# A change to a kernel

A Trainium2 kernel in raw Bass. Each change is traced through the code before it is run; then its result is given, and at the end why.

## The inputs

From the reference program:

~~~python
D_MODEL = 1024
BATCH = 1
SEQ = 1024
DEPTH = 1
D_MIX = D_MODEL
D_POOL = D_MIX // 2
POOL_WINDOWS = (2, 4, 8, 16)
N_POOL_GROUPS = len(POOL_WINDOWS)
POOL_GROUP = D_POOL // N_POOL_GROUPS
HEAD_DIM = 64
D_ATTN = D_MIX - D_POOL
N_HEADS = D_ATTN // HEAD_DIM
N_KV_HEADS = 2
GQA_GROUP = N_HEADS // N_KV_HEADS
D_KV = N_KV_HEADS * HEAD_DIM
WINDOW = 128
BLOCK = 128
IN_WIDTHS = (D_POOL, D_POOL, D_ATTN, D_KV, D_KV, D_ATTN)
D_IN = sum(IN_WIDTHS)
EPS = 1e-6
NEG_INF = -1e30
CHUNK = 64
Q_BLOCK = 128
H_FOX = 8
H_CHK = 8
W_FOX = H_FOX * HEAD_DIM
W_CHK = H_CHK * HEAD_DIM
LEFT_CHUNKS = 8
MAX_REL = 128
N_REL = 2 * MAX_REL + 1
N_BRANCH = 2
D_FF = 4 * D_MODEL
NEG = -1e30
N_IN = 3 * W_FOX + H_FOX + 3 * W_CHK + N_BRANCH * D_MODEL
SPLITS = tuple(np.cumsum([W_FOX, W_FOX, W_FOX, H_FOX, W_CHK, W_CHK, W_CHK]).tolist())
_drawn_inputs = setup_inputs
def setup_inputs(seed=0):
    out = dict(first_inputs(seed))
    for name, value in second_inputs(seed + 1).items():
        if name != "x":
            out[name + "_2"] = value
    return out
def setup_inputs(seed=0):
    import zlib
    import numpy as np
    out = dict(_drawn_inputs(seed))
    spreads = {}
    factors = {'attn_sinks': 5.432,
     'norm1_2': 8.0,
     'rel_bias_2': 3.264,
     'norm2_2': 3.597,
     'final_norm_2': 2.673}
    for name, (base, spread) in spreads.items():
        noise = np.random.default_rng([zlib.crc32(name.encode()), seed]).standard_normal(out[name].shape)
        drawn = base * np.exp(spread * noise) if base else spread * noise
        out[name] = __import__('jax').numpy.asarray(drawn.astype(out[name].dtype))
    for name, factor in factors.items():
        out[name] = (out[name] * factor).astype(out[name].dtype)
    return out
~~~

## The kernel

This version passes the check below. Parts that the changes do not touch are left out, as marked.

~~~python
import concourse.bass as bass
from concourse import mybir
from contextlib import ExitStack
F32 = mybir.dt.float32
F32R = mybir.dt.float32r
ALU = mybir.AluOpType
ACT = mybir.ActivationFunctionType
EPS = 1e-6
NEG = -1e30
BIG = 3.0e38
H = 512
ROUNDS = 6
# ... lines 13 to 17 left out
        self.stream, self.value, self.cost, self.emit, self.after = stream, value, cost, emit, after
# ... lines 19 to 22 left out
    def __init__(self, plan, engine, name, urgency, unit=1, slack=0):
        self.engine, self.name, self.urgency, self.unit = engine, name, urgency, unit
# ... lines 25 to 39 left out
class Plan:
# ... lines 41 to 56 left out
        users = {}
# ... lines 58 to 70 left out
    def forward(self, ranked):
        queues = {e: [] for e in ("tensor", "vector", "scalar", "gpsimd", "sync")}
        free = dict.fromkeys(queues, 0.0)
        by = {e: [s for s in self.streams if s.engine == e] for e in queues}
        at = {s.name: 0 for s in self.streams}
# ... lines 76 to 131 left out
class Ring:
    def __init__(self, n):
        self.n, self.next, self.users = n, 0, [[] for _ in range(n)]
    def take(self):
        i = self.next % self.n
        self.next += 1
        old, self.users[i] = self.users[i], []
        return i, old
    def free(self, i, *steps):
        self.users[i] = [s for s in steps if s is not None]
# ... lines 142 to 145 left out
def act(n):
    return 95 + 0.83 * n
# ... lines 148 to 155 left out
def two_block_kernel(nc, xt, w1, wo1, w2, wfa, wba, wbb, wo2, wup, wdn, poolw, vec, alibi, relb,
# ... lines 157 to 166 left out
    with ExitStack() as scope:
# ... lines 168 to 185 left out
        cst = sb(scope, "cst", [128, 256])
# ... lines 187 to 225 left out
        tg = sb(scope, "tg", [128, 2, H])
# ... lines 227 to 229 left out
        def ps(name):
            return scope.enter_context(nc.psum_tensor(name, [128, H], F32))
        S = [ps("S%d" % i) for i in range(2)]
        TB = [ps("T%d" % i) for i in range(2)]
        PV = ps("PV")
        DB = [ps("D%d" % i) for i in range(3)] + S
# ... lines 236 to 238 left out
        pe_norm = Stream(P, "tensor", "pe_norm", 0)
# ... lines 240 to 250 left out
        a_ev = Stream(P, "scalar", "act_evac", 3)
# ... lines 252 to 276 left out
        on_pool = [False]
        def split(src, dst_hi, dst_lo, waits, *loads_after, rows=1):
# ... lines 279 to 281 left out
            hi = a_w(act(1024), lambda e: e.copy(dst_hi, Wr[:, r, :]), ld, waits)
            sub = g_w if on_pool[0] else v_w
            lo = sub(pool2(1024) if on_pool[0] else dve_shared(1024), lambda e: e.tensor_tensor(
                dst_lo, Wr[:, r, :], dst_hi.bitcast(F32), ALU.subtract), hi, waits)
            raw_ring.free(r, hi, lo)
            return hi, lo
        def weights(src, rows=1):
            w, old = w_ring.take()
            hi, lo = split(src, Wh[:, w, :], Wl[:, w, :], old, rows=rows)
            return w, hi, lo
        def mm_group(out_ap, terms, waits, cost):
            n = len(terms)
            last = None
            for i in range(0, n, 4):
                part = terms[i:i + 4]
                def emit(e, part=part, i=i):
                    for j, (st, mv, _) in enumerate(part):
                        m = e.matmul(out_ap, st, mv, start=(i + j == 0), stop=(i + j == n - 1))
                    return m
                need = [s for t in part for s in t[2]]
                last = pe(cost * len(part), emit, waits if i == 0 else None, need)
            return last
        def product(wslot, hi, lo, kcount, koff, mh, ml, ready, n=H):
            d, old = d_ring.take()
# ... lines 306 to 311 left out
            return d, mm_group(DB[d][:, 0:n], terms, old, 227 * n // H)
# ... lines 313 to 326 left out
        def run_jobs(order, evac, keep=()):
            for src, key, halves in order:
                job = kept.pop(key) if key in kept else weights(src)
                if key in keep:
                    kept[key] = job
                for half in halves:
                    d, t = proj(job, half)
                    w_ring.free(job[0], t)
                    for x in later:
                        x[0] -= 1
                    while later and later[0][0] <= 0:
                        later.pop(0)[1]()
                    f = evac(key, half, d, t)
                    if f:
                        later.append(list(f))
        def split_to(hi_ap, lo_ap, src, n, waits, after, pool_lo):
            hi = a_norm(act(n), lambda e: e.copy(hi_ap, src), after, waits)
# ... lines 344 to 346 left out
        c_ld = once("dma_cst", cst[:, :], consts[:, 0:256], 128, urgency=0)
# ... lines 348 to 362 left out
        def square_alone(half, k, src, ready, cs):
            i, old = hb_ring.take()
# ... lines 365 to 367 left out
        def squares(half, k, src, ready, cs=every, add=None):
            part, x, n = acc[:, half, cs], src[:, half, k, cs], cs.stop - cs.start
            if k == 0:
                s = a_sq(act(n), lambda e: e.activation(part, x, ACT.Square), ready, acc_free[half])
            else:
                i, old = hb_ring.take()
                s = a_sq(act(n), lambda e: e.activation(hb[:, i, cs], x, ACT.Square), ready, old)
                s = (add or v_sq)((pool2 if add else dve_shared)(n), lambda e: e.tensor_tensor(
                    part, part, hb[:, i, cs], ALU.add), s, acc_free[half])
                hb_ring.free(i, s)
            acc_free[half] = [s]
        def rstd(half, cs=every, bank=PV, old=None, extra=None, alone=None):
            old = pv_ring.take()[1] if old is None else old
            b0, b1 = cs.start // 128, cs.stop // 128
            ms, rs = ms_t[:, half * 4 + b0:half * 4 + b1], rs_t[:, half * 4 + b0:half * 4 + b1]
            def sums(e, src=acc[:, half, cs], at=0):
                for b in range(b0, b1):
                    m = e.matmul(bank[:, at + b:at + b + 1], src[:, (b - b0) * 128:(b - b0 + 1) * 128], ones[:, 0:1],
                                 start=True, stop=True)
                return m
            a = pe_norm((b1 - b0) * 112 + 350, sums, acc_free[half], old, c_ld)
            b = v_norm(100, lambda e: e.tensor_scalar(ms, bank[:, b0:b1], 1.0 / 1024, EPS, ALU.mult, ALU.add), a)
            if alone:
                x, squared = alone
                a = pe_norm((b1 - b0) * 112 + 350, lambda e: sums(e, x, 4), squared, b)
# ... lines 393 to 400 left out
            f = pe_norm((b1 - b0) * 109, lambda e: spread(e, bank), c)
            if extra:
                f = pe_norm((b1 - b0) * 109, lambda e: spread(e, extra[0]), c, extra[1])
            acc_free[half] = [a]
            return f
        def to_h(half, k, src, gcol, rs, waits):
            i, old = hb_ring.take()
            a = v_norm(dve(H) + 50, lambda e: e.scalar_tensor_tensor(
                hb[:, i, :], src[:, half, k, :], vc[:, gcol + k:gcol + k + 1], PV[:, :], ALU.mult, ALU.mult),
                rs, old, norm_in, loaded)
            hi = a_norm(act(H), lambda e: e.copy(Hh[:, half, k, :], hb[:, i, :]), a, waits)
            lo = v_nlo(dve_shared(H), lambda e: e.tensor_tensor(Hl[:, half, k, :], hb[:, i, :],
                                                          Hh[:, half, k, :].bitcast(F32), ALU.subtract), hi, waits)
# ... lines 414 to 421 left out
        for half in range(2):
# ... lines 423 to 431 left out
        for half in range(2):
# ... lines 433 to 443 left out
            rsb_ready[half] = a_norm(act(H), lambda e, half=half: e.copy(rsb[:, half, :], PV[:, :]), rs)
# ... lines 445 to 448 left out
        def scaled(half, d, t):
            return v_ev(dve(H), lambda e: e.tensor_tensor(DB[d][:, :], DB[d][:, :], rsb[:, half, :], ALU.mult), t,
# ... lines 451 to 453 left out
        def q_evac(QQ, half, d, t, waits):
            cs, bank = cols(half), DB[d]
            h0 = a_ev(act(H), lambda e: e.activation(QQ(0)[0:64, cs], bank[0:64, :], ACT.Copy, scale=0.125), t, waits)
            h1 = a_ev(act(H), lambda e: e.activation(QQ(1)[64:128, cs], bank[64:128, :], ACT.Copy, scale=0.125), t)
# ... lines 458 to 463 left out
        def k_evac(K, kset, half, d, t, waits):
            cs, bank = cols(half), DB[d]
            r = [slice(0, 64), slice(64, 128)]
            for h in range(2):
                hi = a_ev(act(H), lambda e, h=h: e.copy(K[r[h], h, 0, cs], bank[r[h], :]), t, waits)
            ends = [hi]
            for h in range(2):
                lo = v_ev(dve(H), lambda e, h=h: e.tensor_tensor(
                    K[r[h], h, 1, cs], bank[r[h], :], K[r[h], h, 0, cs].bitcast(F32), ALU.subtract), hi)
                ends.append(lo)
                ends.append(dma(d_k[kset][half][h], K[r[1 - h], h, :, cs].bitcast(F32), K[r[h], h, :, cs].bitcast(F32),
                                256, lo, waits))
            d_ring.free(d, lo)
            return ends
        def v_copy(d, t, scale=None):
            if scale is not None:
                a = v_ev(dve(H), lambda e: e.tensor_tensor(vt[:, :], DB[d][:, :], rsb[:, scale, :], ALU.mult), t,
                         rsb_ready[scale], vt_free[0])
            else:
                a = a_ev(act(H), lambda e: e.copy(vt[:, :], DB[d][:, :]), t, vt_free[0])
            d_ring.free(d, a)
            return a
        def v_evac(V, half, ready, waits):
            d, old = d_ring.take()
            def tr(e):
                for b in range(4):
                    m = e.transpose(DB[d][:, b * 128:b * 128 + 128], vt[:, b * 128:b * 128 + 128], ident)
                return m
            t = pe(4 * 109, tr, ready, old)
            vt_free[0] = t
            src = DB[d][:, :].rearrange("p (b h c) -> p b h c", b=4, h=2)
            dst = V[:, :, half * 4:half * 4 + 4, :].rearrange("p h b c -> p b h c")
            hi = a_ev(act(H), lambda e: e.copy(dst[:, :, :, 0:64], src), t, waits)
            lo = v_ev(dve(H), lambda e: e.tensor_tensor(dst[:, :, :, 64:128], src,
                                                        dst[:, :, :, 0:64].bitcast(F32), ALU.subtract), hi, waits)
# ... lines 499 to 508 left out
        def swa_front(qt, b):
# ... lines 510 to 512 left out
            si, sold = s_ring.take()
            pi, pold = spr.take()
# ... lines 515 to 546 left out
        def swa_back(row):
# ... lines 548 to 550 left out
            ti, told = t_ring.take()
            xi, xold = ptr.take()
            lo_col = kbs[0] * 256
            def tr(e):
                for kb in kbs:
                    for hh in range(2):
                        m = e.transpose(TB[ti][:, kb * 256 + hh * 128:kb * 256 + hh * 128 + 128],
                                        SPs[:, pi, hh, kb * 128:kb * 128 + 128], ident)
                return m
            t = pe_tr(109 * 2 * len(kbs), tr, nr, told)
# ... lines 561 to 563 left out
            hi = a_pt(act(n), lambda e: e.copy(ph[:, lo_col:H], TB[ti][:, lo_col:H]), t, xold, norm1_end)
# ... lines 565 to 567 left out
            _, pvold = pv_ring.take()
            def pv(e):
                todo = [(kb, p) for kb in kbs for p in (ph, pl)]
                for i, (kb, p) in enumerate(todo):
                    m = e.matmul(PV[:, 0:256], Vs[:, g, b - 1 + kb, :], p[:, kb * 256:kb * 256 + 256],
# ... lines 573 to 576 left out
            for hh in range(2):
                ct = C[hh * 64:hh * 64 + 64, half, 4 + qt, (b % 4) * 128:(b % 4) * 128 + 128]
                c = a_o(act(128), lambda e, hh=hh, ct=ct: e.copy(ct, PV[64:128, hh * 128:hh * 128 + 128]), p, norm1_end)
            for hh in range(2):
                ct = C[hh * 64:hh * 64 + 64, half, 4 + qt, (b % 4) * 128:(b % 4) * 128 + 128]
                o = v_o(dve(128), lambda e, hh=hh, ct=ct: e.tensor_tensor(
                    ct, PV[0:64, hh * 128:hh * 128 + 128], ct, ALU.add), c)
# ... lines 584 to 590 left out
        tg_ring = Ring(2)
        def silu2(d, t):
            i, old = tg_ring.take()
            a = a_ev(act(H), lambda e: e.activation(tg[:, i, :], DB[d][:, :], ACT.Tanh, scale=0.5), t, old)
            s = v_ev(dve(H), lambda e: e.scalar_tensor_tensor(tg[:, i, :], tg[:, i, :], 1.0, DB[d][:, :],
# ... lines 596 to 602 left out
        def ev1(key, half, d, t):
# ... lines 604 to 616 left out
            elif kind == "ag":
                s, st = silu2(d, t)
                ct = C[:, half, 4 + i, :]
                f = v_ev(dve_shared(H), lambda e: e.scalar_tensor_tensor(ct, ct, 0.5, tg[:, s, :], ALU.mult, ALU.mult),
                         st, o_done[i, half])
                tg_ring.free(s, f)
                c_done[half, 4 + i] = f
            elif kind == "u":
# ... lines 625 to 631 left out
                cp = v_ev(dve(H), lambda e: e.tensor_tensor(into, DB[d][:, :], rsb[:, half, :], ALU.mult), t,
# ... lines 633 to 644 left out
                waits = [last, pb_free[half], attn1_end[-1]]
                if half == 0:
                    m = v_ev(90, lambda e: e.tensor_tensor(pt[:, 0:16], src[:, 16:32], rcp[:, g, :], ALU.mult), waits, rc_ld)
# ... lines 648 to 650 left out
                else:
                    f = v_ev(dve_shared(H), lambda e: e.scalar_tensor_tensor(
                        pt, src[:, 16:528], 1.0 / w, uu[:, 16:528], ALU.mult, ALU.subtract), waits)
# ... lines 654 to 658 left out
        def pool_mix(g, half, s, st):
                m, old = d_ring.take()
                mx = pe(858, lambda e: e.matmul(DB[m][:, :], pwt[:, g * 128:g * 128 + 128], pb[:, half, :],
                                                start=True, stop=True), pooled[g, half], old, pw)
                pb_free[half] = mx
                f = v_ev(dve(H), lambda e: e.scalar_tensor_tensor(
                    C[:, half, g, :], DB[m][:, :], sm[:, 8 + g:9 + g], tg[:, s, :], ALU.mult, ALU.mult),
                    mx, st, hsc, norm1_end)
                d_ring.free(m, f)
                tg_ring.free(s, f)
# ... lines 669 to 672 left out
        both = [0, 1]
# ... lines 674 to 676 left out
        def together(half, *jobs):
            banks_ = [d_ring.take() for _ in jobs]
            for k in range(0, 8, 2):
                for (wh, wl, hi, lo, key), (d, old) in zip(jobs, banks_):
                    for n, (W, X, wr) in enumerate(((wh, Hh, hi), (wh, Hl, hi), (wl, Hh, lo))):
                        def emit(e, k=k, n=n, W=W, X=X, d=d):
                            for j in (k, k + 1):
                                m = e.matmul(DB[d][:, :], W[:, j * 128:j * 128 + 128], X[:, half, j, :],
# ... lines 685 to 688 left out
            for (wh, wl, hi, lo, key), (d, old) in zip(jobs, banks_):
                f = ev1(key, half, d, t)
                if f:
                    later.append(list(f))
# ... lines 693 to 695 left out
        for (n, key), (wh, wl) in zip(first, places):
            resident.append((wh, wl, *split(w1[n], wh, wl, None), key))
# ... lines 698 to 700 left out
        on_pool[0] = True
# ... lines 702 to 720 left out
        run_jobs(J([(10, ("q", 2), both)]), ev1)
        attention1(2)
        run_jobs(J([(11, ("q", 3), both)]), ev1)
        attention1(3)
        run_jobs(J([(14 + i, ("ag", i), both) for i in range(3)]), ev1)
# ... lines 726 to 728 left out
        on_pool[0] = False
        pool_jobs = []
        for g in range(4):
            pool_jobs += [(4 + g, ("pg", g), both), (g, ("u", g), both)]
        run_jobs(J(pool_jobs + [(17, ("ag", 3), both)]), ev1)
# ... lines 734 to 736 left out
        for half in range(2):
# ... lines 738 to 741 left out
        for half in range(2):
# ... lines 743 to 747 left out
        def ev2(n, half, d, t):
            cp = a_ev(act(H), lambda e: e.copy(y[:, half, n, :], DB[d][:, :]), t, h_ready[half][n], h_ready[half][7], h_ready[half][k_order[4]])
# ... lines 750 to 752 left out
        def residual_and_norm(half):
            rs = rstd(half)
            xs = []
            for k in range(8):
                yk, xk = y[:, half, k, :], xb[:, half, k, :]
                a = v_norm(dve(H) + 50, lambda e, k=k, yk=yk: e.scalar_tensor_tensor(
                    yk, yk, vc[:, G_POST + k:G_POST + k + 1], PV[:, :], ALU.mult, ALU.mult), rs, y_ready[half, k])
                b = v_res(dve_shared(H), lambda e, yk=yk, xk=xk: e.tensor_tensor(xk, xk, yk, ALU.add), a, xb_ld[half, k // 2])
                xs.append(b)
# ... lines 762 to 770 left out
        for half in range(2):
            on_pool[0] = False
            run_jobs([(wo1[n], n, [half]) for n in range(8)], ev2)
            if half == 0:
                x1_spill0, _, y0_end = residual_and_norm(0)
        x1_spill1, norm2_end, y_end = residual_and_norm(1)
# ... lines 777 to 783 stand in the diff
        def forget_weights():
            r, rold = raw_ring.take()
            w, wold = w_ring.take()
            ld = dma(d_w[r], Wr[:, r, 0:64], wfa, 32, rold)
            src = Wr[:, r, 0:64].rearrange("p (k c) -> p k c", k=8)
            dst = Wh[:, w, 0:128].rearrange("p (k c) -> p k c", k=8)
            hi = a_w(act(64), lambda e: e.copy(dst[:, :, 0:8], src), ld, wold)
            lo = v_w(dve(64), lambda e: e.tensor_tensor(dst[:, :, 8:16], src, dst[:, :, 0:8].bitcast(F32),
                                                        ALU.subtract), hi)
            raw_ring.free(r, hi, lo)
            return w, dst, lo
        def forget_proj(job, half):
            w, Wf, ready = job
            d, old = d_ring.take()
            terms = [(Wf[:, k, :], Hh[:, half, k, :], h_ready[half][k][0:1] + [ready]) for k in range(8)]
            terms += [(Wf[:, k, :], Hl[:, half, k, :], h_ready[half][k]) for k in range(8)]
# ... lines 800 to 817 stand in the diff
            v = v_res(80, lambda e: e.tensor_tensor(z, fat[:, :, 0:8], fat[:, :, 8:16], ALU.add), cp)
            v = v_res(80, lambda e: e.tensor_tensor(z, z, vc[:, FB:FB + 8].unsqueeze(1).broadcast_to([128, 8, 8]),
                                                   ALU.add), v)
            v = v_res(80, lambda e: e.tensor_scalar(m_, z, 0.0, None, ALU.min), v)
            v = v_res(80, lambda e: e.scalar_tensor_tensor(a_, z, 0.0, m_, ALU.max, ALU.subtract), v)
            a = a_sq(300, lambda e: e.activation(a_, a_, ACT.Exp, scale=-1.0), v)
            v = v_res(80, lambda e: e.tensor_scalar(a_, a_, 1.0, None, ALU.add), a)
            a = a_sq(1600, lambda e: e.activation(a_, a_, ACT.Ln), v)
            v = v_res(80, lambda e: e.tensor_tensor(LL[:, :, :], m_.rearrange("p b h -> p h b"),
                                                   a_.rearrange("p b h -> p h b"), ALU.subtract), a)
            L2 = LL[:, :, :].rearrange("p h b -> p (h b)")
            def cum(e):
                e.matmul(PV[:, 0:64], triu[:, :], L2, start=True, stop=True)
                return e.matmul(PV[:, 64:128], ones, L2, start=True, stop=True)
            t = pe_norm(900, cum, v, cp, tri_ld)
            a = a_sq(act(64), lambda e: e.copy(LL[:, :, :], PV[:, 64:128].rearrange("p (h b) -> p h b", h=8)), t)
            for b in range(1, 7):
                v = v_res(80, lambda e, b=b: e.tensor_tensor(LL[:, :, b], LL[:, :, b - 1], LL[:, :, b], ALU.add), a if b == 1 else v)
            c0 = v_res(100, lambda e: e.tensor_copy(cq[:, :, 0:1], PV[:, 0:64].rearrange("p (h b) -> p h b", h=8)[:, :, 0:1]), v)
            c1 = v_res(100, lambda e: e.tensor_tensor(cq[:, :, 1:8], PV[:, 0:64].rearrange("p (h b) -> p h b", h=8)[:, :, 1:8],
                                                     LL[:, :, 0:7], ALU.add), v)
            t = pe_norm(109, lambda e: e.transpose(PV[0:64, 128:256], cq[:, :, :].rearrange("p h b -> p (h b)"), ident), c1)
            a = a_sq(act(128), lambda e: e.activation(triu[0:64, :], PV[0:64, 128:256], ACT.Copy, scale=-1.0), t)
            pv_ring.free(0, a)
            s = dma(d_s[2], cd, triu[0:64, :], 32, a)
            return c1, s
        slot = []
        for par in range(2):
            slot.append({"QQ": T["QQ%d" % par], "K": T["K%d" % par], "V": T["V%d" % par]})
# ... lines 847 to 849 left out
        cstate = {}
        pair_end = {}
        o_spill = {}
        def head_bias(hd):
            s = hd % 2
            if hd < 8:
                ld = dma(d_nb[s], nb[:, s, :],
                         bass.AP(cd.tensor, hd * 1024, [[0, 128], [1, 1024]]), 512, nb_free[s], cstate["spill"])
# ... lines 858 to 865 left out
        def row_front(hd, qb, bias):
            par, hh = (hd // 2) % 2, hd % 2
            sl = slot[par]
# ... lines 869 to 871 left out
            pi, pold = spr2.take()
# ... lines 873 to 876 left out
            if fox:
                ci = (hd * 8 + qb)
                cap = cq[:, :, :].rearrange("p h b -> p (h b)")[:, ci:ci + 1]
                bb = g_b(pool(nk), lambda e: e.tensor_scalar(buf, nb[:, s, 0:nk], 1.0, cap, ALU.mult, ALU.add),
                         bias, pold, cstate["cq"], x_end)
# ... lines 882 to 896 left out
            for ci_, (a0, a1) in enumerate(chunks):
                si, sold = s_ring.take()
# ... lines 899 to 917 left out
        def pair_back(hd, j, rows):
            par, hh = (hd // 2) % 2, hd % 2
            sl = slot[par]
            q0, q1 = 2 * j, 2 * j + 1
            blocks = []
            for kb in range(rows[0]["k0"], q1 + 1):
                qs = [q for q, r in ((0, rows[0]), (1, rows[1])) if r["k0"] <= kb <= 2 * j + q]
                blocks.append((kb, qs))
            full = [b for b in blocks if len(b[1]) == 2]
            part = [b for b in blocks if len(b[1]) == 1]
            groups, cur, used = [], [], 0
            for b in full + part:
                if used + len(b[1]) > 4:
                    groups.append(cur)
                    cur, used = [], 0
                cur.append(b)
                used += len(b[1])
            groups.append(cur)
            _, pvold = pv_ring.take()
            n_mm = 2 * len(blocks)
            done = 0
            for gi, grp in enumerate(groups):
                ti, told = t_ring.take()
                xi, xold = ptr2.take()
                lay, off = [], 0
                for kb, qs in grp:
                    lay.append((kb, qs, off))
                    off += 128 * len(qs)
                def tr(e, lay=lay, ti=ti):
                    for kb, qs, o in lay:
                        for i, q in enumerate(qs):
                            r = rows[q]
                            c0 = (kb - r["k0"]) * 128
                            m = e.transpose(TB[ti][:, o + i * 128:o + i * 128 + 128],
                                            SP[:, r["pi"], c0:c0 + 128], ident)
                    return m
                t = pe_tr(109 * (off // 128), tr, rows[0]["nr"], rows[1]["nr"], told)
                ph, pl = PTb[:, xi, 0, 0:off], PTb[:, xi, 1, 0:off]
                hi = a_pt(act(off), lambda e, ph=ph, ti=ti, off=off: e.copy(ph, TB[ti][:, 0:off]), t, xold, x_end)
# ... lines 957 to 959 left out
                def pv(e, lay=lay, ph=ph, pl=pl, done=done):
                    i = done
                    for kb, qs, o in lay:
                        for p in (ph, pl):
                            m = e.matmul(PV[:, qs[0] * 128:qs[-1] * 128 + 128], sl["V"][:, hh, kb, :],
# ... lines 965 to 973 left out
            oi, oold = os_ring.take()
            c = a_o(act(256), lambda e: e.copy(osb[0:64, oi, :], PV[64:128, 0:256]), pp, oold, x_end)
            o = v_o(dve(256), lambda e: e.tensor_tensor(osb[0:64, oi, :], PV[0:64, 0:256], osb[0:64, oi, :], ALU.add), c)
# ... lines 977 to 989 left out
        def ev3(key, half, d, t):
# ... lines 991 to 1002 left out
            else:
                c = v_copy(d, t)
                def later():
                    st2["v", pr, half] = v_evac(sl["V"], half, c, old)
                return 1, later
# ... lines 1008 to 1031 stand in the diff
                a = a_ev(act(H), lambda e: e.activation(dst, DB[d][:, :], ACT.Tanh, scale=0.5), t, old)
                d_ring.free(d, a)
                if waits is None:
                    w = dma(d_g[s], gd[i, :, cols(half)], dst, 256, a)
                    tg_ring.free(s, w)
                    gate_end[i, half] = w
                    gate_spill[s] = w
                else:
                    gate_end[i, half] = a
            run_jobs([(w2[24 + i], i, both) for i in ids], ev)
# ... lines 1042 to 1049 stand in the diff
            n_spilled += windows[pr]
            if pr < 6:
                run_jobs(w2jobs(pr + 2, both), ev3)
        pass6, pass7 = pair_end[6], pair_end[7]
        oh, ol = T["oh"], T["ol"]
        o_ready = {}
        def load_o(which, src, waits):
            for i in range(4):
                o_ready[which, i] = split(src[i], oh[:, i, :], ol[:, i, :], waits, list(o_spill[which, i].values()))
# ... lines 1059 to 1070 left out
        def raw_job(src, n):
            r, old = raw4.take()
# ... lines 1073 to 1075 left out
        def operand(src, kn, *ready):
            i, old = wq.take()
            wh, wl = wslot(Wh, i, kn), wslot(Wl, i, kn)
            hi = a_w(act(128 * kn), lambda e: e.copy(wh, src), ready, old)
            lo = v_w(dve_shared(128 * kn), lambda e: e.tensor_tensor(wl, src, wh.bitcast(F32), ALU.subtract), hi, old)
            return i, hi, lo
# ... lines 1082 to 1088 stand in the diff
            (r0, l0), (r1, l1) = jobs
            A11, A12 = cut(r0)
            A21, A22 = cut(r1)
            sx = [x[:, 0:128 * kn].rearrange("p (j f) -> p j f", j=kn) for x in sx_bufs]
            source, used0, used1 = {}, [], []
            cost = pool2(128 * kn)
            if 5 in which:
                s1 = g_s(cost, lambda e: e.tensor_tensor(sx[0], A21, A22, ALU.add), l1, sx_users[0])
                s2 = g_s(cost, lambda e: e.tensor_tensor(sx[1], sx[0], A11, ALU.subtract), s1, l0, sx_users[1])
                source[6], source[5] = (sx[1], s2), (sx[0], s1)
                used1.append(s1)
            if 7 in which:
                s3 = g_s(cost, lambda e: e.tensor_tensor(sx[2], A11, A21, ALU.subtract), l0, l1, sx_users[2])
                source.update({1: (A11, l0), 2: (A12, l0), 4: (A22, l1), 7: (sx[2], s3)})
                used0.append(s3)
                used1.append(s3)
            if 5 in which:
                s4 = g_s(cost, lambda e: e.tensor_tensor(sx[3], A12, sx[1], ALU.subtract), s2, l0, sx_users[3])
                source[3] = (sx[3], s4)
# ... lines 1108 to 1114 stand in the diff
            source, size, mine, raws = {}, {}, {}, []
            for jobs, cut, kn, which, act_slots in classes:
                found, used = weight_sums(jobs, cut, kn, which)
                source.update(found)
                raws += used
# ... lines 1120 to 1126 stand in the diff
                kn, name = size[p], mine[p]
                w, hi, lo = operand(src, kn, ready)
                lows[p] = lo
                sh, sl = slots[name]
                bank = spare if bk == 3 else banks[set_n][bk]
                first = bk not in begun
                begun.add(bk)
# ... lines 1134 to 1138 left out
                for i in range(0, len(terms), 4):
                    part = terms[i:i + 4]
                    def emit(e, part=part, i=i, n=len(terms), bank=bank, first=first):
                        for j, (st, mv, _) in enumerate(part):
# ... lines 1143 to 1145 left out
                    t = pe(227 * len(part), emit, (t_ring.users[1] if bk == 3 else gate[bk]) if i == 0 else None,
                           [s for x in part for s in x[2]])
                wq.free(w, t)
                slot_last[name] = [t]
                f = evac(p, bank, t)
                if bk == 3:
                    t_ring.users[1] = [f]
                else:
                    gate[bk] = [f]
# ... lines 1155 to 1174 left out
        def load_gate(i, *waits):
            ld = dma(d_gl[i % 4], gate_place(i)(i % 8, slice(0, 1024)), gd[i], 512, gate_end[i, 0], gate_end[i, 1],
                     waits, gate_end.get(i - 4))
# ... lines 1178 to 1188 left out
        for k in range(4):
            ld = dma(d_o4[k], o_raw[:, k, :], oad[k], 512, att_end, list(o_spill[0, k].values()))
            hi = a_t(act(1024), lambda e, k=k: e.copy(oh[:, k, :], o_raw[:, k, :]), ld, pass6)
            lo = v_t(dve_shared(1024), lambda e, k=k: e.tensor_tensor(
                ol[:, k, :], o_raw[:, k, :], oh[:, k, :].bitcast(F32), ALU.subtract), hi, pass6)
            o_split.append([hi, lo])
        for name, k0 in (("B11", 0), ("B21", 2), ("B22", 2)):
            slot_ready[name] = o_split[k0:k0 + 2]
        for name, (half, j) in place.items():
# ... lines 1198 to 1202 left out
        for k in range(2):
            x = {(t, j): o_raw[:, k + 2 * j, cols(t)] for t in both for j in both}
# ... lines 1205 to 1210 left out
            for name in ("T2", "T3", "T1", "T4"):
                src, (sh, sl) = x[place[name]], slots[name]
                hi = a_t(act(H), lambda e, sh=sh, src=src, k=k: e.copy(sh[:, k, :], src), made[name], att_end)
# ... lines 1214 to 1218 left out
        banks = [[DB[0], DB[1], DB[2]], [S[0], S[1], TB[0]]]
# ... lines 1220 to 1223 left out
        part_old = [list(tg_ring.users[0]), list(vt_free), list(tg_ring.users[1])]
        def branch_evac(n0):
            p1, u2, u3 = tg[:, 0, :], vt[:, :], tg[:, 1, :]
            s = {}
            def plus(dst, b, *after):
                return v_ev(dve(H), lambda e: e.tensor_tensor(dst, b, p1, ALU.add), after)
# ... lines 1230 to 1235 left out
            def evac(p, bank, t):
                b = bank[:, :]
                if p == 1:
                    s["p1"] = a_ev(act(H), lambda e: e.copy(p1, b), t, part_old[0])
                    return s["p1"]
                if p == 2:
                    return gate_times(0, n0, b, t, False)
                if p == 6:
                    s["u2"] = plus(u2, b, t, s["p1"], part_old[1])
                    return s["u2"]
                if p == 7:
                    s["u3"] = plus(u3, b, t, s["p1"], part_old[2])
                    return s["u3"]
                if p == 4:
                    c = plus(p1, b, t, s["u2"], s["u3"])
                    part_old[0] = [gate_times(0, n0 + 1, p1, c)]
# ... lines 1252 to 1254 left out
                part_old[i] = [gate_times(1, n0 + 1 if p == 5 else n0, dst, c)]
                return c
            return evac
# ... lines 1258 to 1261 left out
        for n2 in range(4):
            group([([raw_job(wba[n2][:, i * H:i * H + H], H) for i in range(2)], half_cut, 2, (1, 2, 3, 4, 5, 6, 7), up_slots)],
                  branch_evac(2 * n2))
        t = pe.steps[-1]
        tg_ring.users[:] = part_old[0], part_old[2]
# ... lines 1267 to 1271 left out
        t_ring.users[0] = bank_old[1][2]
# ... lines 1273 to 1277 left out
        def branch_b(n2):
            job = weights(wbb[n2])
            for half in both:
                for n in (2 * n2, 2 * n2 + 1):
# ... lines 1282 to 1284 left out
                    a = v_ev(dve(H), lambda e, d=d, gv=gv: e.scalar_tensor_tensor(
                        gv, gv, 1.0, DB[d][:, :], ALU.add, ALU.mult), t, gate_end[8 + n, half])
# ... lines 1287 to 1297 left out
        gates(range(12, 13), att_end)
        load_o(1, obd, branch_a_end)
        for i in range(8, n_spilled):
            load_gate(i, branch_a_end, o_ready[1, 3][0])
        gates(range(13, 14), att_end)
        branch_b(0)
        gates(range(14, 15), att_end)
        branch_b(1)
        gates(range(15, 16), att_end)
# ... lines 1307 to 1309 left out
        for half in both:
# ... lines 1311 to 1314 left out
        for half in range(2):
# ... lines 1316 to 1319 left out
        def ev4(n, half, d, t):
            xk = xe[:, half, n, :]
            f = v_ev(dve(H), lambda e: e.tensor_tensor(xk, DB[d][:, :], xk, ALU.add), t, x2_ld[half, n // 2])
# ... lines 1323 to 1333 left out
        def norm_h(half, gcol, order):
            rs = rstd(half)
            for k in order:
                xk = xe[:, half, k, :]
                a = v_norm(dve(H) + 50, lambda e, xk=xk, k=k: e.scalar_tensor_tensor(
                    xk, xk, vc[:, gcol + k:gcol + k + 1], PV[:, :], ALU.mult, ALU.mult), rs, x2_sp[half, k], loaded)
                hi = a_norm(act(H), lambda e, xk=xk, k=k: e.copy(Hh[:, half, k, :], xk), a, h_users[half])
# ... lines 1341 to 1346 left out
        for half in range(2):
            run_jobs([(wo2[n], n, [half]) for n in range(8)], ev4s)
# ... lines 1349 to 1355 left out
        r_ring.users[:] = tg_ring.users
        fs_spill = {}
        d_fs = [Stream(P, "sync", "dma_fs%d" % i, 0, 16) for i in range(2)]
        def ev_up(f, half, d, t):
            i, old = r_ring.take()
            r = tg[:, i, :]
            a = a_ev(act(H), lambda e: e.activation(r, DB[d][:, :], ACT.Relu), t, old, branch_end)
            v = v_ev(dve(H), lambda e: e.scalar_tensor_tensor(r, DB[d][:, :], 0.0, r, ALU.max, ALU.mult), a)
# ... lines 1364 to 1366 left out
        run_jobs([(wup[f], f, [0]) for f in range(4)], ev_up, (2, 3))
        for name, half, k0 in (("B11", 0, 0), ("B21", 0, 4), ("B12", 1, 0), ("B22", 1, 4)):
# ... lines 1369 to 1374 left out
        for k in range(4):
# ... lines 1376 to 1381 left out
            for name, src, done in (("T1", x[0, 0], t1), ("T3", x[1, 0], t3), ("T2", x[1, 1], t2), ("T4", x[0, 1], t4)):
                sh, sl = slots[name]
                hi = a_tn[name](act(H), lambda e, sh=sh, src=src, k=k: e.copy(sh[:, k, :], src), done, branch_end)
# ... lines 1385 to 1388 left out
        run_jobs([(wup[f], f, [1]) for f in (2, 3, 0, 1)], ev_up)
# ... lines 1390 to 1399 left out
        raw4.users[3] = acc_free[0] + acc_free[1]
        d_w4 = d_w + [Stream(P, "sync", "dma_w3", 2, 16)]
        banks = [[DB[0], DB[1], DB[2]], [S[0], S[1], TB[0]]]
# ... lines 1403 to 1411 left out
        held = {"p1": list(r_ring.users[0]), "u2": list(r_ring.users[1]), "u3": list(vt_free)}
        stage_old = [list(sums_end), list(sums_end)]
        p1b, u2b, u3b = tg[:, 0, :], tg[:, 1, :], vt[:, :]
        def up_evac(g, separate=False):
# ... lines 1416 to 1420 left out
            def evac(p, bank, t):
                b = bank[:, :]
                if p == 1:
                    s["p1"] = a_ev(act(H), lambda e: e.copy(p1b, b), t, held["p1"])
                    return s["p1"]
                if p == 6:
                    s["u2"] = v_ev(dve(H), lambda e: e.tensor_tensor(u2b, b, p1b, ALU.add), t, s["p1"], held["u2"])
# ... lines 1428 to 1431 left out
                if p == 2:
                    r = a_ev(act(H), lambda e: e.activation(one(0), b, ACT.Relu), t, old)
                    f[11] = v_ev(dve(H), lambda e: e.scalar_tensor_tensor(one(0), b, 0.0, one(0), ALU.max, ALU.mult), r)
                    return f[11]
                if p == 7:
                    s["u3"] = v_ev(dve(H), lambda e: e.tensor_tensor(u3b, b, p1b, ALU.add), t, s["p1"], held["u3"])
# ... lines 1438 to 1446 left out
                if p == 4:
                    c = v_ev(dve(H), lambda e: e.tensor_tensor(one(1), b, p1b, ALU.add), t, s["p1"], old)
                    held["p1"] = [s["u2"], s["u3"], c]
                    f[21] = square(1, c)
                    return c
                if separate:
                    s["p3"] = a_ev(act(H), lambda e: e.copy(one(7), b), t, old)
# ... lines 1454 to 1458 left out
            def finish():
# ... lines 1460 to 1466 left out
                for i, (o0, o1, done) in enumerate(((0, 3, [f[11], f[21], f[22]]), (3, 4, [t4]), (4, 7, [t1, t2, t3]))):
# ... lines 1468 to 1470 left out
                    sent.append(sp_prev[q])
                f_spill[g] = sent
                stage_old[g % 2] = sent + [t3]
            return evac, finish
# ... lines 1475 to 1480 left out
        def fill(src, kn, after):
# ... lines 1482 to 1488 left out
            for k in range(0, kn, 2):
                h2, l2 = sh[:, k:k + 2, :], sl[:, k:k + 2, :]
                hi = a_f(act(1024), lambda e, h2=h2, l2=l2: e.copy(h2, l2.bitcast(F32)), ld, old)
# ... lines 1492 to 1497 left out
        for g in range(14):
            evac, finish = up_evac(g, g == 0)
            if g == 8:
                std[0] = fill(fsd[0], 4, [f_spill[7], [fs_spill[0, f] for f in range(4)]])
            group([([raw_job(wup[4 + 2 * g + i], 1024) for i in range(2)], up_cut, 4, everything, up_slots)], evac,
# ... lines 1503 to 1506 left out
        def down(n2, half):
# ... lines 1508 to 1510 left out
            for n in (2 * n2, 2 * n2 + 1):
# ... lines 1512 to 1514 left out
                std_done.append(t)
                xk = xe[:, half, n, :]
                f = v_ev(dve(H), lambda e, d=d, xk=xk: e.tensor_tensor(xk, DB[d][:, :], xk, ALU.add), t, x_add[half, n])
# ... lines 1518 to 1538 left out
        unused.append(std[0])
# ... lines 1540 to 1542 left out
        p1_old = [held["p1"], held["u2"]]
        def down_evac(n0, par, have):
            p1t = tg[:, par, :]
            s = {}
            def add(half, n, b, t):
                xk = xe[:, half, n, :]
                x_add[half, n] = v_ev(dve(H), lambda e: e.tensor_tensor(xk, b, xk, ALU.add), t, x_add[half, n])
                return x_add[half, n]
            def add_p1(half, n):
                xk = xe[:, half, n, :]
                x_add[half, n] = g_t(pool2(H), lambda e: e.tensor_tensor(xk, xk, p1t, ALU.add), s["p1"], x_add[half, n])
                return x_add[half, n]
# ... lines 1555 to 1575 stand in the diff
                return add(1, n0, b, t)
            return evac
        def down_cut(kn):
            def cut(r):
                tiles = raw_buf(r)[:, 0:256 * kn].rearrange("p (j i f) -> p i j f", i=2, f=128)
# ... lines 1581 to 1584 left out
        classes = {5: (6, 5, 3), 1: (1, 2, 7, 4)}
        now = {5: {}, 1: {}}
        def next_chunk(which, at):
            c, kn, p0 = chunks[at]
            sent = [s for g in range(p0, p0 + kn) for s in f_spill[g]]
            for i, p in enumerate(classes[which]):
                late = std_done[min(5 + i, 7)] if at == 0 and which == 1 else None
                name = fill(fd[p - 1, :, p0:p0 + kn, :], kn, [sent, late])
                if p in now[which]:
                    unused.append(now[which][p])
                now[which][p] = name
        for step in range(18):
            at = {}
            for which in (5, 1):
                n, j = divmod(step - lag[which], 4)
                if 0 <= n < 4:
                    at[which] = n
                    if j == 0:
                        next_chunk(which, n)
            if 5 not in at and std[1] is None:
                unused += [now[5][p] for p in classes[5]]
                std[1] = fill(fsd[1], 4, [fs_spill[1, f] for f in range(4)])
            j = step % 4
            parts = []
            for n in sorted(set(at.values()), reverse=True):
                c, kn, _ = chunks[n]
                jobs = [raw_job(wdn[c, 2 * j + i, :, 1024 - 256 * kn:1024], 256 * kn) for i in range(2)]
# ... lines 1612 to 1618 stand in the diff
        hb_ring = Ring(4)
        for i in range(4):
            hb_ring.users[i] = [s for u in sx_users for s in u]
        d_ring = Ring(5)
        for i in range(5):
# ... lines 1624 to 1629 left out
        def store(half, k0, k1, cs, *after, by=None):
            if by:
                stores.append(dma(by, out[half, :, k0:k1, cs], xe[:, half, k0:k1, cs], (cs.stop - cs.start) * (k1 - k0) / 2, after))
                return
            s = d_out[len(stores) % len(d_out)]
            stores.append(dma(s, out[half, :, k0:k1, cs], xe[:, half, k0:k1, cs], (cs.stop - cs.start) * (k1 - k0) / 2,
                              after, stores[-len(d_out):][:1] if len(stores) >= len(d_out) else None))
        def last_finals(cuts, one, other):
# ... lines 1638 to 1647 left out
            rs1 = rstd(1, cuts[1], *other, extra=(PV, pv_ring.take()[1]), alone=alone)
# ... lines 1649 to 1655 left out
            cp = a_q(act(n), lambda e: e.copy(spread, PV[:, cs]), rs1, sums_done[0], rs0)
# ... lines 1657 to 1665 left out
        def final(half):
            acc_free[half] = sums_done[0]
            rs = rstd(half)
            for k in range(8):
                xk = xe[:, half, k, :]
                a = v_fin(dve(H), lambda e, xk=xk, k=k: e.scalar_tensor_tensor(
                    xk, xk, vc[:, G_FIN + k:G_FIN + k + 1], PV[:, :], ALU.mult, ALU.mult), rs)
# ... lines 1673 to 1682 left out
        spare = unused.pop(0)
        sh, sl = (x.rearrange("p (j k) h -> p j (k h)", j=2) for x in slots[spare])
        places = [(Wh[:, i, :], Wl[:, i, :]) for i in (w_ring.next % 2, 1 - w_ring.next % 2)]
        places += [(sh[:, j, :], sl[:, j, :]) for j in range(2)]
        olds = [w_ring.users[w_ring.next % 2], w_ring.users[1 - w_ring.next % 2], slot_last[spare], slot_last[spare]]
# ... lines 1688 to 1692 left out
        for cs in quarters:
            for n in range(8):
                d, old = d_ring.take()
# ... lines 1696 to 1700 left out
                t = mm_group(DB[d][:, 0:H // 2], terms, old, 119)
                xk = xe[:, 1, n, cs]
                f = v_ev(dve(H // 2), lambda e, d=d, xk=xk: e.tensor_tensor(xk, DB[d][:, 0:H // 2], xk, ALU.add),
# ... lines 1704 to 1716 left out
        written = stores + [x1_spill0, x1_spill1, cstate["spill"]] + [s.steps[-1] for s in d_o + d_g + d_sp]
# ... lines 1718 to 1790 left out
~~~

## The check

Each version is built for the chip and then run in the instruction-level simulator with its race detector on. The run must end, and the outputs must be finite and agree with the reference within bounds. A version can fail by a data race, a semaphore race, a deadlock, NaN or inf, wrong values, a read of memory that it has not written, or a refusal by the build. The simulator fills memory that was never written with NaN and refuses most reads of bytes that still belong to an earlier tile.

## Change 1, to the kernel above

~~~diff
--- before.py
+++ after.py
@@ -777,7 +777,7 @@
         k_order[:] = range(8)
         x_end = norm2_end + [x1_spill0, x1_spill1]
         nb, osb, fat, SP, PTb = T["nb"], T["os"], T["fat"], T["SP"], T["PTb"]
-        fT = tg[0:16, :, :].rearrange("p a b -> p (a b)")
+        fT = [tg[32 * half:32 * half + 16, 0, :] for half in both]
         cq, LL, triu = T["cq"], T["LL"], T["triu"]
         tri_ld = once("dma_triu", triu[:, :], consts[:, 320:448], 64, norm2_end)
         f_parts = {}
@@ -800,18 +800,19 @@
             t = mm_group(DB[d][0:16, :], terms, old, 227)
             w_ring.free(w, t)
             h_users[half] = t
-            c = a_ev(act(H), lambda e: e.copy(fT[:, half * H:half * H + H], DB[d][0:16, :]), t)
+            c = a_ev(act(H), lambda e: e.copy(fT[half], DB[d][0:16, :]), t)
             d_ring.free(d, c)
             f_parts[half] = c
         def forget_cumulate():
             _, old = pv_ring.take()
             def tr(e):
                 for b in range(8):
-                    m = e.transpose(PV[:, b * 16:b * 16 + 16], fT[:, b * 128:b * 128 + 128], cst[0:16, 0:16])
+                    p = b // 4 * 32
+                    m = e.transpose(PV[:, b * 16:b * 16 + 16], fT[b // 4][:, b % 4 * 128:b % 4 * 128 + 128],
+                                    cst[p:p + 16, p:p + 16])
                 return m
             t = pe_norm(8 * 109, tr, f_parts[0], f_parts[1], old)
             tg_ring.free(0, t)
-            tg_ring.free(1, t)
             ft = fat[:, :, 0:16]
             z, m_, a_ = fat[:, :, 16:24], fat[:, :, 0:8], fat[:, :, 8:16]
             cp = a_sq(act(128), lambda e: e.copy(ft, PV[:, 0:128].rearrange("p (b c) -> p b c", b=8)), t, norm2_end)
@@ -1008,24 +1009,16 @@
         def w2jobs(pr, halves, kinds="qkv"):
             base = 0 if pr < 4 else 12
             return [(w2[base + {"q": 0, "k": 4, "v": 8}[kd] + pr % 4], (kd, pr), halves) for kd in kinds]
-        run_jobs(w2jobs(0, [0]) + w2jobs(1, [0], "qv"), ev3)
-        forget_proj(forget_weights(), 0)
-        run_jobs(w2jobs(1, [0], "k"), ev3)
-        on_pool[0] = False
-        run_jobs(w2jobs(0, [1]), ev3)
-        forget_proj(forget_weights(), 1)
-        cstate["cq"], cstate["spill"] = forget_cumulate()
-        run_jobs(w2jobs(1, [1]), ev3)
         gate_end = {}
         ma_r, ma_x, gb_r, gb_x = (T[n] for n in ("ma_r", "ma_x", "gb_r", "gb_x"))
         ma = lambda n, cs: ma_x[:, n, cs] if n < 1 else ma_r[:, n - 1, cs]
         gbv = lambda n, cs: gb_r[:, n, cs] if n < 1 else gb_x[:, n - 1, cs]
         def gate_place(i):
             return ma if i < 8 else gbv
-        def gates(ids, waits=None):
+        def gates(ids, waits=None, only=None):
             def ev(i, half, d, t):
                 if waits is None:
-                    s, old = tg_ring.take()
+                    s, old = (only, tg_ring.users[only]) if only else tg_ring.take()
                     dst = tg[:, s, :]
                 else:
                     dst, old = gate_place(i)(i % 8, cols(half)), waits
@@ -1042,8 +1035,17 @@
         d_g = [Stream(P, "sync", "dma_g%d" % i, 0, 16) for i in range(2)]
         d_gl = [Stream(P, "sync", "dma_gl%d" % i, 2, 16) for i in range(4)]
         gate_spill = {}
-        windows = [2, 1, 1, 1, 1, 1, 1, 4]
-        n_spilled = 0
+        run_jobs(w2jobs(0, [0]) + w2jobs(1, [0], "qv"), ev3)
+        forget_proj(forget_weights(), 0)
+        run_jobs(w2jobs(1, [0], "k"), ev3)
+        gates(range(1), only=1)
+        on_pool[0] = False
+        run_jobs(w2jobs(0, [1]), ev3)
+        forget_proj(forget_weights(), 1)
+        cstate["cq"], cstate["spill"] = forget_cumulate()
+        run_jobs(w2jobs(1, [1]), ev3)
+        windows = [2, 1, 1, 1, 1, 1, 1, 3]
+        n_spilled = 1
         for pr in range(8):
             attention2(pr)
             gates(range(n_spilled, n_spilled + windows[pr]))
@@ -1082,7 +1084,9 @@
         def block_of(slot, k):
             return slot[k] if isinstance(slot, list) else slot[:, k, :]
         all_order = ((1, 0), (6, 1), (2, 0), (7, 1), (5, 2), (4, 1), (3, 2))
-        one_class_order = ((5, 2), (6, 1), (3, 2), (1, 0), (7, 1), (2, 0), (4, 1))
+        down_order = ((1, 0), (2, 1), (6, 0), (5, 2), (7, 0), (3, 2), (4, 0))
+        down_last_order = ((1, 0), (2, 1), (7, 0), (4, 2))
+        down_first_order = ((5, 2), (6, 0), (3, 2))
         early_order = ((1, 0), (3, 3), (6, 1), (2, 0), (7, 1), (5, 2), (4, 1))
         group_n = [0]
         def weight_sums(jobs, cut, kn, which):
@@ -1108,7 +1112,7 @@
                 used0 += [s2, s4]
                 sx_users[0], sx_users[1] = [s2], [s4]
             return source, ((r0, used0, (1, 2)), (r1, used1, (4,)))
-        def group(classes, evac, spare=None):
+        def group(classes, evac, spare=None, orders=None):
             set_n = group_n[0] % 2
             group_n[0] += 1
             gate = bank_old[set_n]
@@ -1120,7 +1124,7 @@
                 for p in which:
                     size[p], mine[p] = kn, act_slots[p]
             lows, begun = {}, set()
-            for p, bk in early_order if spare else all_order if len(source) == 7 else one_class_order:
+            for p, bk in orders or (early_order if spare else all_order):
                 if p not in source:
                     continue
                 src, ready = source[p]
@@ -1555,21 +1559,25 @@
             def evac(p, bank, t):
                 b = bank[:, :]
                 if p == 1:
-                    s["p1"] = a_ev(act(H), lambda e: e.copy(p1t, b), t, p1_old[par])
-                    p1_old[par] = [add_p1(1, n0 + 1), add_p1(0, n0 + 1)]
+                    f = [add(0, n0, b, t)]
                     if 6 not in have:
-                        p1_old[par].append(add_p1(1, n0))
-                    return s["p1"]
+                        s["p1"] = a_ev(act(H), lambda e: e.copy(p1t, b), f[0], p1_old[par])
+                        p1_old[par] = [add_p1(1, n0)]
+                        f.append(s["p1"])
+                    return f
+                if p == 2:
+                    return add(0, n0, b, t)
                 if p == 6:
                     f = [add(1, n0, b, t)]
-                    if 1 in have:
-                        p1_old[par].append(add_p1(1, n0))
                     if 7 not in have:
                         f += [add(1, n0 + 1, b, t), add(0, n0 + 1, b, t)]
                     return f
-                if p == 2:
-                    return add(0, n0, b, t)
-                if p in (7, 5):
+                if p == 7:
+                    f = [add(1, n0 + 1, b, t)]
+                    if 6 not in have:
+                        f.append(add(0, n0 + 1, b, t))
+                    return f
+                if p == 5:
                     return add(1, n0 + 1, b, t)
                 if p == 4:
                     return add(0, n0 + 1, b, t)
@@ -1612,7 +1620,8 @@
                 ps = [p for which in at if at[which] == n for p in classes[which]]
                 parts.append((jobs, down_cut(kn), kn, ps, {p: now[which][p] for which in at if at[which] == n
                                                            for p in classes[which]}))
-            group(parts, down_evac(2 * j, step % 2, [p for part in parts for p in part[3]]))
+            group(parts, down_evac(2 * j, step % 2, [p for part in parts for p in part[3]]),
+                  orders=down_order if len(at) == 2 else down_first_order if 5 in at else down_last_order)
         to_whole_jobs()
         for half in range(2):
             acc_free[half] = acc_free[half] + raw4.users[3]
~~~

### Trace

1. Hunks in order.
- `fT` changes from `tg[0:16, :, :]` flattened to a list: `tg[0:16, 0, :]` and `tg[32:48, 0, :]`.
- `forget_proj` copies `DB[d][0:16, :]` into `fT[half]`. `tr` in `forget_cumulate` reads `fT[b // 4]` with `cst[p:p + 16, p:p + 16]`, and `tg_ring.free(1, t)` is gone.
- Gate 0 moves before the half-1 projections through `gates(range(1), only=1)`. `windows[-1]` becomes 3 and `n_spilled` starts at 1.
- `group` takes `orders`. Three down orders replace `one_class_order`.
- `down_evac` has new additions for p = 1, 2, 7 and 5, and its call passes an order.

2. Shape and operands of `fT`. `fT[0]` is 16 partitions by 512 at partition 0, and `fT[1]` is the same at partition 32. For b=0, p=0 and columns are 0:128. For b=3, p=0 and columns are 384:512. For b=4, p=32, `fT[1][:, 0:128]`, `cst[32:48, 32:48]`. For b=7, p=32, columns 384:512. `cst[0:16, 0:16]` was the identity corner and `ident` serves 128-wide transposes, so the diagonal block at 32 is identity too. Both operands of one transpose start at the same partition. The ScalarE copy moves partition 0 to 32; `osb[0:64]` from `PV[64:128]` already crosses partitions that way. Every byte is written before `t`, which waits `f_parts[0], f_parts[1]`.

3. Who else uses `tg` slot 0 between the projections? Gate 0 takes `(only, tg_ring.users[only])`; `only` is 1, so the test is true and slot 1 is used. Half 0 waits `users[1]`, spills, and frees with `w`; half 1 waits that `w` before it overwrites. The slot is left with its own spill as user, so dropping `free(1, t)` takes away no needed wait. Slot 0 gets `t`, its last reader. The next `take` of either slot finds the right user.

4. Names and counts. `gate_end`, `gates`, `d_g` and `gate_spill` are all set before the moved call. The windows sum to 2+6+3 = 11, plus 1 gives 12; the old sum was 2+6+4 = 12. So `range(8, n_spilled)` and `gates(range(12, 13), ...)` stay in step. The Hh data of half 1 is guarded by `h_ready`, filled by `residual_and_norm(1)` earlier.

5. Do the transposes collide in `PV`? The loop issues b=3 with K=16 at partition 0, then b=4 with K=16 at partition 32, with no wait between: `tr` is one PE step. The row tile follows from the operands' start partition, so b=0..3 sit in row tile 0 and b=4..7 in row tile 32. All write `PV[:, b * 16:b * 16 + 16]`, 128 partitions of one bank, so the same four quadrants. The Trainium skill (PSUM) states that two TensorE writes from different row tiles of one tiling mode into one bank and quadrant raise a collision, at four or more fp32 columns per matmul, and that software must synchronise them. Here each writes 16 columns. The disjoint column ranges (48:64 against 64:80) do not help, as the unit is bank by quadrant.

6. Could queue order close it? The Trainium skill (TensorE) says matmuls start and end in program order, yet different row groups run concurrently, starting about 4 ns apart. In-order completion does not keep the two write streams apart. The old code had every `fT` block at partition 0, one row tile, so it lacked this case. No printed line puts b=4 after the end of b=3: `t = pe_norm(8 * 109, tr, ...)` places its waits on the whole step only. The conflict stands.

7. Down order with both classes: (1,0),(2,1),(6,0),(5,2),(7,0),(3,2),(4,0). `first = bk not in begun` starts a bank once, later products accumulate.
- Bank 0 holds P1, P1+P6, P1+P6+P7, then P1+P6+P7+P4. Bank 1 holds P2. Bank 2 holds P5, then P5+P3.
- Additions: (0,n0) gets P1 then P2. (1,n0) gets P1+P6 and P5+P3. (1,n0+1) gets P5 and P1+P6+P7. (0,n0+1) gets P1+P6+P7+P4.
- These equal the sums that `branch_evac` forms, and since each term is linear, classes of different chunks may share a step.

8. First steps, only class 5: (5,2),(6,0),(3,2). P6 goes to three blocks as 7 is absent, P5 to (1,n0+1), P5+P3 to (1,n0). Complete.

9. Last steps, only class 1: (1,0),(2,1),(7,0),(4,2). P1 goes to (0,n0) from the bank and to (1,n0) through `p1t`. Bank 0 then holds P1+P7, added to (1,n0+1) and (0,n0+1). P4 from bank 2 goes to (0,n0+1). P1 reaches four blocks, P7 two.

10. Does the next bank-0 product overrun the p=1 readers? `f` lists the VectorE add and the ScalarE copy, and `gate[bk] = [f]` holds both; the old p=6 branch also returned a list. The copy waits `f[0]`, so ScalarE and VectorE do not read bank 0 together. `p1_old[par]` holds the only reader of `p1t`, `add_p1(1, n0)`. Each add on `xe` waits the former `x_add[half, n]`, including the GpSimd one.

11. Deadlock: every wait names a step already created, and `down_order` changes only the creation order of operands. `lows` is filled by p, so the order does not alter its keys. The lines that use it for freeing raw slots are left out.

12. Weighing. The gate move and the down reordering hold in counts, sums and waits. The fault that remains is the `PV` bank written from row tiles 0 and 32 back to back, present on every schedule since it lies within one step. The data themselves are right, so the forecast is a PSUM bank conflict at b=3/b=4. The uncertainty is whether the detector tracks row tiles, since a check that takes TensorE order as enough would let the version through.

Verdict before the run: it fails with a data race (chance of passing: 48 in 100).

### Result

The version failed with a data race.

~~~text
PsumBankConflict: PSUM bank conflict (core 0): PE WRITE(PV) and the earlier PE WRITE(PV) both use PSUM bank 4, partitions 0-31, and nothing orders them: the earlier instruction is PE instruction #2020 and engine PE is only synchronized with PE instructions through #2008. PSUM collision: two Tensor Engine matmuls from different row tiles (stationary operands at SBUF partitions 0 and 32, tiling mode 32x128) write the same PSUM bank quadrant (partitions 0-127 and 0-127) without ordering. The PE array runs different row tiles of one tiling mode concurrently; on trn2 this is NRT error 1004 (PSUM_COLLISION) at 4 or more fp32 columns per matmul and silently wrong sums at 1-2 columns.
Prior Instruction I-2521 :  PE Matmult out=[dt.float32@PV_set+48:[[512, 128], [1, 16]]] in=[dt.float32@cst_set:[[256, 16], [1, 16]], dt.float32@tg_set+384:[[1024, 16], [1, 128]]] start_tensor_calc=True stop_tensor_calc=True is_transpose=True tile_size=(32, 128) tile_position=(0, 0) 
Current Instruction I-2522 :  PE Matmult out=[dt.float32@PV_set+64:[[512, 128], [1, 16]]] in=[dt.float32@cst_set+8224:[[256, 16], [1, 16]], dt.float32@tg_set+32768:[[1024, 16], [1, 128]]] start_tensor_calc=True stop_tensor_calc=True is_transpose=True tile_size=(32, 128) tile_position=(32, 0) 
~~~

## Trying a fix

Step 5 found it. `PV_set+48` is b=3, with `cst_set` at partition 0; `PV_set+64` is b=4, with `cst_set+8224`, which is 32 * 256 + 32. The line `p = b // 4 * 32` inside one `tr` step set it off. A repair must order the row tiles: the ScalarE copy of half 0 between them does so and keeps `tg` slot 1 for gate 0.

~~~diff
--- before.py
+++ after.py
@@ -807,14 +807,17 @@
             _, old = pv_ring.take()
             def tr(e):
-                for b in range(8):
-                    p = b // 4 * 32
-                    m = e.transpose(PV[:, b * 16:b * 16 + 16], fT[b // 4][:, b % 4 * 128:b % 4 * 128 + 128],
-                                    cst[p:p + 16, p:p + 16])
+                for b in range(4):
+                    m = e.transpose(PV[:, b * 16:b * 16 + 16], fT[0][:, b * 128:b * 128 + 128], cst[0:16, 0:16])
                 return m
-            t = pe_norm(8 * 109, tr, f_parts[0], f_parts[1], old)
+            def tr_second(e):
+                for b in range(4):
+                    m = e.transpose(PV[:, 64 + b * 16:80 + b * 16], fT[1][:, b * 128:b * 128 + 128], cst[32:48, 32:48])
+                return m
+            t = pe_norm(4 * 109, tr, f_parts[0], f_parts[1], old)
+            cp = a_sq(act(64), lambda e: e.copy(fat[:, 0:4, 0:16], PV[:, 0:64].rearrange("p (b c) -> p b c", b=4)), t, norm2_end)
+            t = pe_norm(4 * 109, tr_second, cp)
             tg_ring.free(0, t)
-            ft = fat[:, :, 0:16]
             z, m_, a_ = fat[:, :, 16:24], fat[:, :, 0:8], fat[:, :, 8:16]
-            cp = a_sq(act(128), lambda e: e.copy(ft, PV[:, 0:128].rearrange("p (b c) -> p b c", b=8)), t, norm2_end)
+            cp = a_sq(act(64), lambda e: e.copy(fat[:, 4:8, 0:16], PV[:, 64:128].rearrange("p (b c) -> p b c", b=4)), t, norm2_end)
             v = v_res(80, lambda e: e.tensor_tensor(z, fat[:, :, 0:8], fat[:, :, 8:16], ALU.add), cp)
             v = v_res(80, lambda e: e.tensor_tensor(z, z, vc[:, FB:FB + 8].unsqueeze(1).broadcast_to([128, 8, 8]),
~~~

The chain is half-0 transposes, ScalarE copy, half-1 transposes, ScalarE copy, each waiting for the one before. No row-tile pair and no engine pair then meets in the `PV` bank. The two copies fill `fat[:, 0:8, 0:16]` as before, and `cum` still waits the last copy. One more PE and one more ScalarE step shift counts and the planned order, and the moved gate or the down reordering could still hide a fault; the trace found none there. Chance of passing: 84 in 100.

The patched version passed the check.

The run confirms the forecast in the simulator; the patched version was not run on a chip. The patch cures the fault: the first ScalarE copy orders the two row tiles. The try's "must order the row tiles" is too strict: writing the second four transposes to another PSUM bank, or keeping both halves of `fT` at one start partition, would also remove the conflict. It gives up issuing all eight transposes as one step, and the first four still wait for `f_parts[1]`, which they do not read. Gate 0 in slot 1 and the down reordering stay, though no run tested either alone.

## Why change 1 failed

The Trainium skill (PSUM) gives the rule: different row tiles of one tiling mode may not write one bank and quadrant at the same time, disjoint columns included, and software must order them. Before the change every `fT` block lay at partition 0, so `tr` had one row tile and queue order was enough. A chip would be harmed: the skill gives error 1004 at four or more fp32 columns.

The trace in hindsight. The trace's forecast was right. Step 5 decided it, and step 6 rightly refused program order as a cure. Two clauses are false. Step 1 lists new additions in `down_evac` for p = 2 and 5, but each still makes the one addition it made before, to (0, n0) and to (1, n0 + 1); the additions that change are those for p = 1, 6 and 7. Step 11 says that `down_order` changes only the creation order of operands, but it also moves products to other banks (against `all_order`, P2 from bank 0 to 1, and P6, P7 and P4 from bank 1 to 0), as step 7 itself uses. The fault depends on neither. The result settles the doubt in step 12: the detector does track row tiles. The patched version keeps the gate move, the `cst[32:48, 32:48]` operand and the down reordering, and passes with them together, which agrees with steps 2 to 4 and 7 to 10. Step 2 took the identity from `ident`, whose definition is left out, and step 11 leaned on left-out lines for freeing raw slots. Step 7's cumulative sums rest partly on left-out accumulation lines and on the likeness to `branch_evac`.

To carry over. When a change moves matmul or transpose operands to another 32-partition start, check whether matmuls from the old and new row tiles, in one tiling mode, write the same PSUM bank and quadrant without a wait or an explicit drain between them; disjoint columns and PE program order do not separate them.
